# A change to a kernel

A Trainium2 kernel in raw Bass. Each change is traced through the code before it is run; then its result is given, and at the end why.

## The inputs

From the reference program:

~~~python
D_MODEL = 1024
BATCH = 1
SEQ = 512
DEPTH = 2
GRID_W = 64
CTX_LEN = 256
EPS = 1e-6
CONV_K = 3
DN_HEADS = 4
DN_DK = 128
DN_DV = 128
DN_DIRS = 2
DN_CHUNK = 64
ATT_HEADS = 8
ATT_KV_HEADS = 2
ATT_HD = 64
ATT_GROUPS = ATT_HEADS // ATT_KV_HEADS
Q_BLOCK = 128
ROPE_THETA = 10000.0
ROPE_AXIS_DIM = ATT_HD // 2
SC_DIM = D_MODEL
D_FF = 2816
N_EVEN = (DEPTH + 1) // 2
N_ODD = DEPTH // 2
DN_K_W = DN_HEADS * DN_DK
DN_V_W = DN_HEADS * DN_DV
DN_SCAL_W = DN_DIRS * DN_HEADS
ATT_Q_W = ATT_HEADS * ATT_HD
ATT_KV_W = ATT_KV_HEADS * ATT_HD
OFF_DN_K = 0
OFF_DN_V = OFF_DN_K + DN_K_W
OFF_DN_ALPHA = OFF_DN_V + DN_V_W
OFF_DN_BETA = OFF_DN_ALPHA + DN_SCAL_W
OFF_ATT_K = OFF_DN_BETA + DN_SCAL_W
OFF_ATT_V = OFF_ATT_K + ATT_KV_W
KV_COLS = OFF_ATT_V + ATT_KV_W
QO_DN_Q = 0
QO_DN_G = QO_DN_Q + DN_K_W
QO_ATT_Q = QO_DN_G + DN_V_W
Q_COLS = QO_ATT_Q + ATT_Q_W
PROJ_COLS = KV_COLS + Q_COLS
MIX_W = DN_V_W + ATT_Q_W
kernel_name = 'hybrid_deltanet_gqa_shortconv_dit_trunk'
~~~

The reference program's inputs, by name, type and shape:

~~~text
x: float32 [1, 512, 1024]
c: float32 [1, 1024]
ctx: float32 [1, 256, 1024]
c_ctx: float32 [1024]
mod_w: float32 [2, 1024, 6144]
mod_b: float32 [2, 6144]
norm_mix_pre: float32 [2, 1024]
norm_mix_post: float32 [2, 1024]
norm_ffn_pre: float32 [2, 1024]
norm_ffn_post: float32 [2, 1024]
hyb_w_in: float32 [1, 1024, 2832]
hyb_w_out: float32 [1, 1024, 1024]
dn_conv_w: float32 [1, 3, 1536]
dn_a_log: float32 [1, 2, 4]
dn_dt_bias: float32 [1, 2, 4]
dn_out_norm: float32 [1, 128]
att_q_norm: float32 [1, 64]
att_k_norm: float32 [1, 64]
sc_w_in: float32 [1, 1024, 3072]
sc_conv_w: float32 [1, 3, 1024]
sc_w_out: float32 [1, 1024, 1024]
ffn_w_up: float32 [2, 1024, 5632]
ffn_conv_w: float32 [2, 3, 2816]
ffn_w_down: float32 [2, 2816, 1024]
~~~

## The kernel

This version passes the check below. Parts that the changes do not touch are left out, as marked.

~~~python
import numpy as np
from contextlib import ExitStack
import concourse.bass as bass
from concourse import mybir
F32 = mybir.dt.float32
F32R = mybir.dt.float32r
ALU = mybir.AluOpType
ACT = mybir.ActivationFunctionType
AX = mybir.AxisListType
P = 128
D_MODEL, SEQ, CTX = 1024, 512, 256
ALL = CTX + SEQ
EPS = 1e-6
KC = D_MODEL // P
# ... lines 15 to 20 left out
NT = ALL // P
NTC = CTX // P
NL = NT - NTC
# ... lines 24 to 34 left out
UW = 256
# ... lines 36 to 41 left out
def hybrid_trunk(nc, A, out):
    ctx = ExitStack()
    with ctx:
        base = [(nc.sbuf_base + 31) // 32 * 32]
        end = nc.sbuf_usable_end
        def place(name, cols, dt=F32, at=None):
            off = base[0] if at is None else at
            t = nc.alloc_sbuf_tensor_at(name, [P, cols], dt, offset=off)
            if at is None:
                base[0] += (cols * 4 + 31) // 32 * 32
            assert off + cols * 4 <= end, (name, off + cols * 4, end)
# ... lines 53 to 72 left out
        K = 1024
        def region(name, cols, at, dt=F32):
            return place(name, cols, dt, R + int(at * K))
        h_hi = view(region("h_hi", KC * SEQ, 88, F32R), "p (c t) -> p c t", t=SEQ)
        h_lo = view(region("h_lo", KC * SEQ, 104, F32R), "p (c t) -> p c t", t=SEQ)
        qy, qz, qx = ([region(f"sum_{n}{i}", SEQ, 104 + 4 * k + 2 * i) for i in range(2)] for k, n in enumerate("yzx"))
        acc_y, acc_z = (region(f"sum_acc_{n}", SEQ, 116 + 2 * k) for k, n in enumerate("yz"))
        xT = view(region("xT", NL * D_MODEL, 104), "p (n c) -> p n c", c=D_MODEL)
        zT = x[:, :, :].rearrange("p c t -> p (c t)").rearrange("p (n c) -> p n c", c=D_MODEL)
        y = view(region("y", KC * SEQ, 88), "p (c t) -> p c t", t=SEQ)
        mid_hi = view(region("mid_hi", FC * SEQ, 0, F32R), "p (c t) -> p c t", t=SEQ)
        mid_lo = view(region("mid_lo", FC * SEQ, 44, F32R), "p (c t) -> p c t", t=SEQ)
        mix_hi = view(region("mix_hi", KC * SEQ, 0, F32R), "p (c t) -> p c t", t=SEQ)
        mix_lo = view(region("mix_lo", KC * SEQ, 16, F32R), "p (c t) -> p c t", t=SEQ)
        cv = view(region("cv", KC * SEQ, 32), "p (c t) -> p c t", t=SEQ)
        xin = view(region("xin", NL * D_MODEL, 0), "p (n c) -> p n c", c=D_MODEL)
        cin = view(region("cin", NTC * D_MODEL, 16), "p (n c) -> p n c", c=D_MODEL)
        vrow = view(region("vrow", 5 * P, 24), "p (k n) -> p k n", n=P)
        ctmp = [region(f"ctmp{i}", CTX, 48 + i) for i in range(4)]
        mraw_a = [place(f"mod_raw_a{i}", 16 * P, F32, a0) for i, a0 in
                  enumerate([ring_at + KC * UW * 4 * j for j in range(2, 6)] + [R + j * K for j in (32, 40, 96, 104)])]
        mod_row = region("mod_row", 16 * P, 88)
        mraw_c = [view(place(f"mod_raw_c{i}", KC * UW, F32, ring_at + KC * UW * 4 * i), "p (k n) -> p k n", n=UW)
                  for i in range(MSLOTS)]
        mraw_e = [view(place(f"mod_raw_e{i}", KC * UW, F32, a0), "p (k n) -> p k n", n=UW)
                  for i, a0 in enumerate((tmp_at, R + 73 * K))]
        mraw_f = [view(region(f"mod_raw_f{i}", KC * UW, 72 + 8 * i), "p (k n) -> p k n", n=UW) for i in range(2)]
        mraw_s = [view(region(f"mod_raw_s{i}", KC * UW, 48 + 8 * i), "p (k n) -> p k n", n=UW) for i in range(4)]
        fsum = view(region("late_sums", 6 * UW, 120), "p (j n) -> p j n", n=UW)
        ssum = view(region("late_sums2", 6 * UW, 80), "p (j n) -> p j n", n=UW)
        macc = view(region("mod_sums", 6 * UW, 81), "p (j n) -> p j n", n=UW)
        hc_hi = view(region("hc_hi", KC * CTX, 57, F32R), "p (c t) -> p c t", t=CTX)
        hc_lo = view(region("hc_lo", KC * CTX, 65, F32R), "p (c t) -> p c t", t=CTX)
        xc = view(region("xc", KC * CTX, 73), "p (c t) -> p c t", t=CTX)
        kT = view(region("kT", HEADS * ALL, 0), "p (h t) -> p h t", t=ALL)
        qT = view(region("qT", HEADS * SEQ, 12), "p (h t) -> p h t", t=SEQ)
        vT = view(region("vT", HEADS * ALL, 20), "p (h t) -> p h t", t=ALL)
        gT = view(region("gT", HEADS * SEQ, 32), "p (h t) -> p h t", t=SEQ)
        aq = view(region("aq", HEADS * SEQ, 40), "p (h t) -> p h t", t=SEQ)
        ak = region("ak", ALL, 48)
# ... lines 113 to 119 stand in the diff
        oT = view(place("oT", HEADS * SEQ, F32, slot_at[2]), "p (h t) -> p h t", t=SEQ)
        S = [view(region(f"S{d}", HEADS * P, 65 + 2 * d), "p (h t) -> p h t", t=P) for d in range(2)]
        smallv = view(region("dn_small", 8 * NT * 8, 69), "p (k n c) -> p k n c", k=8, c=8)
        abt = view(region("abt", NT * 16, 70.5), "p (n c) -> p n c", c=16)
        alog = region("alog", 16, 87)
        heads = lambda t: view(t, "p (h t) -> p h t", t=P)
        L = [heads(place(f"dn_l{k}", HEADS * P, F32, slot_at[2 + k // 4] + 2 * K * (k % 4))) for k in range(2 * NT)]
        rvb = [heads(place(f"dn_r{d}", HEADS * P, F32, slot_at[5] + 2 * K * d)) for d in range(2)]
        vnb = [heads(place(f"dn_vn{d}", HEADS * P, F32, slot_at[5] + 2 * K * (2 + d))) for d in range(2)]
        prod = region("sub_prod", 256, 54)
        kd = [heads(region(f"dn_kd{d}", HEADS * P, a0)) for d, a0 in enumerate((55, 62))]
        XT = [[heads(region(f"dn_xt{d}{i}", HEADS * P, a0)) for i, a0 in enumerate(at)] for d, at in enumerate(((71, 73), (81,)))]
        X = [[heads(region(f"dn_x{d}{i}", HEADS * P, a0)) for i, a0 in enumerate(at)] for d, at in enumerate(((75,), (77, 79)))]
        zs = [heads(region(f"dn_zs{d}", HEADS * P, 83 + 2 * d)) for d in range(2)]
        gat = [region(f"blocks{g}", B32 * B32, 88 + 8 * g) for g in range(2)]
        fin = [region(f"blocksT{g}", B32 * B32, 92 + 8 * g) for g in range(2)]
        tinv = region("blocks_inv", B32 * B32, 104)
        tb = [heads(region(f"dn_tb{d}", HEADS * P, 108 + 2 * d)) for d in range(2)]
        qg = [heads(region(f"dn_qg{d}", HEADS * P, 112 + 2 * d)) for d in range(2)]
        kg = [heads(region(f"dn_kg{d}", HEADS * P, 116 + 2 * d)) for d in range(2)]
        z64 = [view(region(f"dn_z64{d}", HEADS * H64, 120 + d), "p (h t) -> p h t", t=H64) for d in range(2)]
        low32 = lambda t, h: t[:, h, :].rearrange("p (r x) -> p r x", r=2)[:, :, 0:B32]
        high32 = lambda t, h: t[:, h, :].rearrange("p (r x) -> p r x", r=2)[:, :, B32:H64]
        all_low32 = lambda t: t[:, :, :].rearrange("p h (r x) -> p h r x", r=2)[:, :, :, 0:B32]
        all_high32 = lambda t: t[:, :, :].rearrange("p h (r x) -> p h r x", r=2)[:, :, :, B32:H64]
        XT_of = lambda k: XT[k % 2][k // 2 % len(XT[k % 2])]
        X_of = lambda k: X[k % 2][k // 2 % len(X[k % 2])]
        flat = lambda t: t[:, :, :].rearrange("p h t -> p (h t)")
        PTh = [view(region(f"PTh{i}", NT * SEQ, a0, F32R), "p (n t) -> p n t", t=SEQ) for i, a0 in enumerate((88, 57))]
        PTl = [view(region(f"PTl{i}", NT * SEQ, a0, F32R), "p (n t) -> p n t", t=SEQ) for i, a0 in enumerate((100, 69))]
        prob = [region(f"prob{i}", ALL, a0) for i, a0 in enumerate((81, 84, 54))]
        stat = region("att_stat", 4 * 32, 112)
        Vh = view(region("Vh", NT * P, 114, F32R), "p (n t) -> p n t", t=P)
        Vl = view(region("Vl", NT * P, 117, F32R), "p (n t) -> p n t", t=P)
        PS = ctx.enter_context(nc.psum_tensor("ps", [P, 8 * 512], F32))
        def bank(b, n=512, o=0):
            return PS[:, b * 512 + o:b * 512 + o + n]
        sems = {}
        def sem(name):
            if name not in sems:
                sems[name] = ctx.enter_context(nc.semaphore(name))
            return sems[name]
# ... lines 162 to 218 left out
        wh = [view(t, "p (k n) -> p k n", n=UW) for t in whi]
        wl = [view(t, "p (k n) -> p k n", n=UW) for t in wlo]
        f32 = lambda a: a.bitcast(F32)
        R1C, R2C, SXX, SU, SV = (dev[:, 2 * NL + NL * i:3 * NL + NL * i] for i in range(5))
        ACC, TURNED = KC - 1, len(TURN_AT)
        def yz_adds(j, t):
            return 2 * (ACC - 1) * j + (2 if j < 3 else 1) * t
        def xz_count(j, t):
            return (KC + ACC - 1) * j + t + 1 + min(max(t - 1, 0), ACC - 1)
        def out_base(j):
            return (0, 4, 4, 0)[j]
        def up_base(f, par):
            return 4 * ((par + f) % 2)
        def spare(j):
            return 4 - out_base(j)
        def sum_bank(j, q):
            return spare(j) + (2 if q else 3)
        def norm_sums(j, q):
            return bank(sum_bank(j, q), NL, NL * q)
        def bc(a, n):
            return a.unsqueeze(2).to_broadcast([a.shape[0], a.shape[1], n])
        def bh(a, n):
            return a.unsqueeze(1).to_broadcast([a.shape[0], n, a.shape[1]])
        EVENTS = [(u, stream, r) for u in range(U_WOUT) for stream in (("ctx", "lat") if u < 6 else ("lat",))
                  for r in range(1 if u == 5 else 2)]
        EV = {(u, stream): n + 1 for n, (u, stream, r) in enumerate(EVENTS)}
        EV_LAT = [n + 1 for n, (u, stream, r) in enumerate(EVENTS) if stream == "lat"]
        LAT_BANK = {e[::2]: n % 4 for n, e in enumerate(e for e in EVENTS if e[1] == "lat")}
        N_CONV = 20
        def hyb_bank(u, stream, r):
            return bank(4 + u % 2, CTX, r * CTX) if stream == "ctx" else bank(LAT_BANK[u, r])
        def conv_jobs(u):
            if u < 4 or u in (6, 7):
                kind, first = (kT, 0) if u < 2 else (vT, 4) if u < 4 else (qT, 8)
                for stream in ("ctx", "lat") if u < 4 else ("lat",):
                    for r in range(2):
                        hd = 2 * (u % 2) + r
                        cols = slice(0, SEQ) if u > 4 else slice(0, CTX) if stream == "ctx" else slice(CTX, ALL)
                        yield stream, r, kind[:, hd, cols], hyb_bank(u, stream, r), first + hd
        items = ([(kT[:, h, :], ALL) for h in range(HEADS)] + [(qT[:, h, :], SEQ) for h in range(HEADS)]
                 + [(aq[:, h, :], SEQ) for h in range(HEADS)] + [(ak[:, :], ALL)])
# ... lines 260 to 265 stand in the diff
            return e * NT + j if e < 4 else 4 * NT + (e - 4) * NL + j if e < 8 else 4 * (NT + NL) + 2 * (NL * (e - 8) + j)
        item_cols = [slice(0, 4 * NT), slice(4 * NT, 4 * (NT + NL)), slice(4 * (NT + NL), 4 * (NT + NL) + 8 * NL + 2 * NT)]
        def att_part(l):
            if l < 4:
                return aq[:, l, :], item_col(8 + l, 0), vec[:, 0, V_QN:V_QN + 1]
            cols, j = ((slice(CTX, ALL), NTC), (slice(0, CTX), 0))[l - 4]
            return ak[:, cols], item_col(12, j), vec[:, 0, V_KN:V_KN + 1]
        def rope_tile(e):
            return aq[:, e, :] if e < 4 else ak[:, CTX:ALL]
        block = ctx.enter_context(nc.Block())
        @block.sync
        def _(sp):
            w_in = A["hyb_w_in"][0].rearrange("(k p) n -> p k n", p=P)
            w_out = A["hyb_w_out"][0]
            sc_in = A["sc_w_in"][0].rearrange("(k p) n -> p k n", p=P)
            sc_out = A["sc_w_out"][0].rearrange("(k p) n -> p k n", p=P)
            up = [A["ffn_w_up"][f].rearrange("(k p) n -> p k n", p=P) for f in range(2)]
            down = [A["ffn_w_down"][f].rearrange("(k p) n -> p k n", p=P) for f in range(2)]
            sp.dma_start(const[:, 0:2, :].rearrange("p k n -> p (k n)"), A["const"][:, 0:2 * P]).then_inc(sem("const_in"), 16)
            sp.dma_start(vrow[V_C:V_C + KC, 0, :], A["c"].rearrange("l (c p) -> (l c) p", p=P)).then_inc(sem("c_in"), 16)
            sp.dma_start(vrow[V_CCTX:V_CCTX + KC, 0, :], A["c_ctx"].rearrange("(c p) -> c p", p=P)).then_inc(sem("c_in"), 16)
            def mod_source(j):
                layer, part = divmod(8 + j, MODS // 2)
                return A["mod_w"][layer].rearrange("(k p) n -> p k n", p=P)[:, :, part * UW:(part + 1) * UW]
            def load_early(j):
                if j == 0:
                    sp.wait_ge(sem("h"), 2 * KC)
                elif j >= 2:
                    sp.wait_ge(sem("mod_acc"), acc_c(j - 2))
                sp.dma_start(mraw_e[j % 2][:, :, :], mod_source(j)).then_inc(sem(f"mod_e{j % 2}"), 16)
            def load_mod_pair(j):
                s, users = slot_of(j), slot_users(j)
                if users and users[-1] >= LATE:
                    sp.wait_ge(sem("late"), late_sums(users[-1]))
                elif users:
                    sp.wait_ge(sem("mod_done"), 2 * (users[-1] + 1))
                elif s == 3:
                    sp.wait_ge(sem("Z"), 4 * NT)
                elif s == 5:
                    sp.wait_ge(sem("o"), 8)
                    sp.wait_ge(sem("S"), 2 * NT - 2)
# ... lines 307 to 311 left out
            def raw_free(u):
                sp.wait_ge(sem("w_lo"), cnt(u - 1))
            for k in range(KC):
                if k == 4:
                    sp.dma_start(cin[:, :, :], A["ctx"][0].rearrange("(n p) c -> p n c", p=P)).then_inc(sem("ctx_in"), 16)
                    sp.dma_start(xin[:, :, :], A["x"][0].rearrange("(n p) c -> p n c", p=P)).then_inc(sem("x_in"), 16)
                sp.dma_start(mraw_a[k][:, :], A["mod_w"][0][k * P:(k + 1) * P, 0:16 * P]).then_inc(sem(MOD_IN[k]), 16)
            for u in range(2):
                sp.dma_start(rv[u][:, :, :], w_in[:, :, u * UW:(u + 1) * UW]).then_inc(sem(f"w_raw{u}"), 16)
            sp.dma_start(const[:, 2:, :].rearrange("p k n -> p (k n)"), A["const"][:, 2 * P:]).then_inc(sem("const_rest"), 16)
            sp.dma_start(alog[:, 0:8], A["dn_a_log"][0].rearrange("d h -> (d h)").unsqueeze(0).to_broadcast([P, 8])).then_inc(sem("gate_in"), 16)
            sp.dma_start(alog[:, 8:16], A["dn_dt_bias"][0].rearrange("d h -> (d h)").unsqueeze(0).to_broadcast([P, 8])).then_inc(sem("gate_in"), 16)
            for u in range(2, 12):
                s = u % 2
                if u == 4:
                    sp.wait_ge(sem("h"), 2 * KC)
                raw_free(u)
                if u < 4:
                    sp.dma_start(rv[s][:, :, :], w_in[:, :, u * UW:(u + 1) * UW]).then_inc(sem(f"w_raw{s}"), 16)
                elif u == 4:
                    sp.dma_start(rv[s][:, :, :], w_in[:, :, O_AK:O_AK + UW]).then_inc(sem(f"w_raw{s}"), 16)
                elif u == 5:
                    sp.dma_start(rv[s][:, :, 0:P], w_in[:, :, O_ALPHA:O_ALPHA + P]).then_inc(sem(f"w_raw{s}"), 16)
                elif u < 8:
                    sp.dma_start(rv[s][:, :, :], w_in[:, :, O_Q + (u - 6) * UW:O_Q + (u - 5) * UW]).then_inc(sem(f"w_raw{s}"), 16)
                elif u < 10:
                    sp.dma_start(rv[s][:, :, :], w_in[:, :, O_G + (u - 8) * UW:O_G + (u - 7) * UW]).then_inc(sem(f"w_raw{s}"), 16)
                else:
                    for r in range(2):
                        for a in range(2):
                            o, to = O_AQ + a * 4 * HD + (2 * (u - 10) + r) * HD, r * P + a * HD
                            sp.dma_start(rv[s][:, :, to:to + HD], w_in[:, :, o:o + HD]).then_inc(sem(f"w_raw{s}"), 16)
                for j in early_at(u - 2):
                    load_early(j)
            def load_wout(u):
                s, q = u % 2, u - U_WOUT
                raw_free(u)
                cols = slice(q * UW, (q + 1) * UW)
                sp.dma_start(rv[s][:, 0:4, :], w_out[0:512, cols].rearrange("(k p) n -> p k n", p=P)).then_inc(sem(f"w_raw{s}"), 16)
                for a in range(2):
                    part = w_out[512 + 256 * a:768 + 256 * a, cols]
                    sp.dma_start(rv[s][HD * a:HD * (a + 1), 4:8, :], part.rearrange("(t p) n -> p t n", p=HD)).then_inc(sem(f"w_raw{s}"), 16)
            sp.wait_ge(sem("tile"), 2 * U_WOUT)
            sp.dma_start(cosT[:, :], A["cos"]).then_inc(sem("rope_in"), 16)
            sp.dma_start(sinT[:, :], A["sin"]).then_inc(sem("rope_in"), 16)
            for u in range(U_WOUT - 2, U_WOUT + 2):
                for j in early_at(u):
                    load_early(j)
            load_wout(12)
            for j in range(ATT0, LATE):
                load_mod_pair(j)
            sp.wait_ge(sem("mod_done"), 2 * LATE)
            load_wout(13)
            for j in range(LATE, LATE + 2):
                load_mod_pair(j)
            load_wout(14)
            load_wout(15)
            def ffn_loads(f, U_UP, U_DOWN):
                def upb(i):
                    for part in range(2):
                        u = 2 * i + (U_UP + part)
                        raw_free(u)
                        o = i * UW
                        sp.dma_start(rv[part][:, :, :], up[f][:, :, bass.ds(o + part * D_FF, UW)]).then_inc(sem(f"w_raw{part}"), 16)
                if f == 0:
                    for i in range(7):
                        upb(i)
                        if i >= 3:
                            load_mod_pair(LATE + i - 1)
                rep(sp, FC // 2, upb, skip=7 if f == 0 else 0)
                def downb(i):
                    for q in range(6):
                        u = 6 * i + (U_DOWN + q)
                        k0, nk = DCH[q % 3]
                        raw_free(u)
                        o = i * (2 * UW) + (q // 3) * UW
                        sp.dma_start(rv[q % 2][:, 0:nk, :], down[f][:, k0:k0 + nk, bass.ds(o, UW)]).then_inc(sem(f"w_raw{q % 2}"), 16)
                rep(sp, 2, downb)
            ffn_loads(0, U_UP0, U_DOWN0)
            def load_sc_in(p):
                u = U_SCIN + p
                o = (p // 2) * UW + (1 + p % 2) * D_MODEL if p < 8 else (p - 8) * UW
                raw_free(u)
                sp.dma_start(rv[u % 2][:, :, :], sc_in[:, :, o:o + UW]).then_inc(sem(f"w_raw{u % 2}"), 16)
            for p in range(12):
                load_sc_in(p)
                if p >= 2 and p - 2 < PAIRS - SC0:
                    load_mod_pair(SC0 + p - 2)
            load_mod_pair(SC0 + 10)
            def sqb(src, U0):
                def body(i):
# ... lines 403 to 413 left out
        def _(pe):
            mm, tr = nc.tensor.matmul, nc.tensor.transpose
            def mm3(dst, cols, nk, xh, xl, s, k0=0, first=True, last=True, between=None):
                for k in range(nk):
                    if between:
                        next(between, None)
                    hi, lo = cols(wh, k), cols(wl, k)
                    mm(dst, hi, xh[:, k0 + k, :], start=first and k == 0, stop=False)
                    mm(dst, hi, xl[:, k0 + k, :], start=False, stop=False)
                    i = mm(dst, lo, xh[:, k0 + k, :], start=False, stop=last and k == nk - 1)
                return i
            def mm3_first(banks, s, xh, xl, h_count, names, shared=False):
                for k in range(KC):
                    pe.wait_ge(sem("h"), h_count + k + 1)
                    for r, b in enumerate(banks):
# ... lines 429 to 479 left out
                    i = tr(bank(4 + c // 2 % 2, P, (c % 2) * CTX + n * P), cin[:, n, c * P:(c + 1) * P], ident)
                if c % 2:
                    i.then_inc(sem("xT"), 1)
            pe.wait_ge(sem("x_in"), 16)
            for c in range(KC):
                if c == 0:
                    pe.wait_ge(sem("cev"), KC // 2 - 1)
                if c == 1:
                    pe.wait_ge(sem("cev"), KC // 2)
                if c >= 2:
                    pe.wait_ge(sem("xev"), c - 1)
                for n in range(NL):
                    i = tr(bank(4 + c % 2, P, n * P), xin[:, n, c * P:(c + 1) * P], ident)
                i.then_inc(sem("xT"), 1)
                if c == 4:
                    mod_rows(4)
                if c == 6:
                    mod_rows(5)
            pe.wait_ge(sem("vec_in"), 16 * 14)
            for k, r in enumerate(V_ROWS):
                i = tr(bank(7 if k < 4 else 6, r, P * (k % 4)), vrow[0:r, k, :], const[0:r, C_ID, 0:r])
            i.then_inc(sem("vecT"), 1)
            mod_rows(6)
            pe.wait_ge(sem("vec"), 1)
            pe.wait_ge(sem("xev"), KC)
            post_stat(0, CTX, 5)
            mod_rows(7)
            post_stat(1, SEQ, 7)
            pe.wait_ge(sem("mrow"), 4)
            for m in range(16):
                i = tr(bank(0, 2, 2 * m), mod_row[0:2, m * P:(m + 1) * P], const[0:2, C_ID, 0:2])
            i.then_inc(sem("mod_a"), 1)
            def item_stat(e):
                for _ in item_columns(e):
                    pass
            def item_columns(e):
                g = item_group(e)
                pe.wait_ge(sem("nsq"), e + 1)
                if e == 4:
                    pe.wait_ge(sem("abt"), 1)
                if e == 8:
# ... lines 521 to 527 stand in the diff
                    yield
            def unit_columns(u):
                for j in early_at(u - 3):
                    pe.wait_ge(sem("mod_acc"), acc_c(j))
# ... lines 532 to 538 stand in the diff
            mm3_first([bank(4, CTX, r * CTX) for r in range(2)], 0, hc_hi, hc_lo, 0, (None, "ctx_tile"), True)
            mm3_first([bank(r) for r in range(2)], 0, h_hi, h_lo, KC, ("tile", "tile"))
            for u in range(1, U_WOUT):
                s = u % 2
                tiles = 1 if u == 5 else 2
                cols = lambda w, k, r: w[s][:, k, r * P:(r + 1) * P]
                pe.wait_ge(sem("w_lo"), u + 1)
                if u < 6:
                    if u >= 2:
                        pe.wait_ge(sem("ev"), cnt(EV[u - 2, "ctx"]))
                    for r in range(tiles):
                        i = mm3(bank(4 + u % 2, CTX, r * CTX), lambda w, k: cols(w, k, r), KC, hc_hi, hc_lo, s)
                    i.then_inc(sem("ctx_tile" if u < 5 else "tile"), 1)
                small = unit_columns(u)
# ... lines 553 to 559 stand in the diff
                    pass
                if u == 7:
                    pe.wait_ge(sem("ev"), EV[5, "lat"])
                    for n in range(NT):
                        i = tr(bank(4, 16, 16 * n), ab[0:16, n * P:(n + 1) * P], const[0:16, C_ID, 0:16])
                    i.then_inc(sem("abT"), 1)
                if u == 10:
                    pe.wait_ge(sem("const_rest"), 16)
                    pe.wait_ge(sem("g"), 1)
                    gm = smallv[:, 0].rearrange("p n c -> p (n c)")
                    for j, w in enumerate((C(C_TRI), C(C_TRI + 1), ones)):
                        i = mm(bank(5, 8 * NT, 64 * j), w, gm, start=True, stop=True)
                    i.then_inc(sem("gsum"), 1)
            def item_rows(e):
                n = items[e][1]
                b = 2 * (e % 2)
                pe.wait_ge(sem("nrc"), item_group(e) + 1)
                pe.wait_ge(sem("nrm"), cnt(e - 1))
                for j in range(n // P):
                    c0 = item_col(e, j)
                    i = mm(bank(b, P, j * P), nsm[:, c0:c0 + 1].to_broadcast([P, P]), ident, start=True, stop=True)
                i.then_inc(sem("nrow"), 1)
            def att_rows(l):
                t, c0, _ = att_part(l)
                pe.wait_ge(sem("nrc"), 3)
                pe.wait_ge(sem("nrm"), 8 + l)
                for j in range(t.shape[1] // P):
                    for half in range(2):
                        c = c0 + 2 * j + half
                        i = mm(bank(6, P, j * P)[HD * half:HD * (half + 1)], nsm[:, c:c + 1].to_broadcast([P, HD]),
# ... lines 590 to 595 stand in the diff
                item_stat(e)
            for e in range(4, 8):
                item_rows(e)
            for u in range(U_WOUT - 3, U_WOUT + 3):
                mod_columns(early_at(u))
            def gate_rows(k, b):
                d, n = k % 2, CHUNK_ORDER[k % 2][k // 2]
                for h in range(HEADS):
                    i = mm(bank(b, P, h * P), smallv[:, 0, n, 4 * d + h:4 * d + h + 1].to_broadcast([P, P]),
                           C(C_TRI + d), start=True, stop=True)
                return i
            def chunk(k):
                n = CHUNK_ORDER[k % 2][k // 2]
                return slice(n * P, (n + 1) * P)
            def coupling(k):
                b = 2 * (k % 3)
                if k >= 3:
                    pe.wait_ge(sem("E"), k - 2)
                    pe.wait_ge(sem("M"), k - 2)
                gate_rows(k, b).then_inc(sem("gc"), 1)
                for h in range(HEADS):
                    i = mm(bank(b + 1, P, h * P), kT[:, h, chunk(k)], kT[:, h, chunk(k)], start=True, stop=True)
                i.then_inc(sem("gc"), 1)
            def turned_product(k, level):
                d = k % 2
                if level == 0:
                    pe.wait_ge(sem("ex"), 4 * (k // 2) + 1 + d)
                    if k >= 2:
                        pe.wait_ge(sem("zs"), z_count(k // 2 - 1, 1, d))
                    else:
                        pe.wait_ge(sem("M"), 2 * NT)
                else:
                    pe.wait_ge(sem("Xa"), 2 * k + 1)
                for h in range(HEADS):
                    b = bank(2 * d + 1, H64, h * H64)
                    if level == 0:
                        i = mm(b, L[k][:, h, :], high32(XT_of(k), h), start=True, stop=True)
                    else:
                        i = mm(b[0:H64], L[k][:, h, 0:H64], XT_of(k)[:, h, H64:P], start=True, stop=True)
                i.then_inc(sem("Z"), 1)
# ... lines 636 to 674 left out
                    pe.wait_ge(sem("S"), k - 1)
# ... lines 676 to 727 left out
                pe.wait_ge(sem("S"), k - 1)
# ... lines 729 to 814 left out
            pe.wait_ge(sem("on"), 2 * HEADS)
# ... lines 816 to 833 left out
            def first_pair(b0, U, h_count, b_warm, lag=3):
                def k_tile(part, k):
                    for r in range(2):
                        b, hi, lo = bank(b0 + 2 * part + r), *(w[part][:, k, r * P:(r + 1) * P] for w in (wh, wl))
                        mm(b, hi, h_hi[:, k, :], start=k == 0, stop=False)
                        mm(b, hi, h_lo[:, k, :], start=False, stop=False)
                        i = mm(b, lo, h_hi[:, k, :], start=False, stop=k == KC - 1)
# ... lines 841 to 872 left out
            def last_tile(j, dst, cols, nk, xh, xl, s, k0=0, first=True, hook=None):
                def part(a, b):
                    for k in range(a, b):
                        hi, lo = cols(wh, k), cols(wl, k)
# ... lines 877 to 890 left out
            def out_units(u0, j, ready, count):
                b0 = out_base(j)
                for u in range(4):
# ... lines 894 to 911 left out
                    for r in range(2):
# ... lines 913 to 919 left out
                        if t < KC - 1:
                            i = mm3(bank(b0 + t % 4), tcol(r), KC, mix_hi, mix_lo, s)
# ... lines 922 to 936 left out
            def ffn(f, U_UP, U_DOWN):
                j = 2 * f + 1
                def up_pair(i, par, j0, first=False):
# ... lines 940 to 943 left out
                    for part in range(2):
                        slot[0] = part
                        pe.wait_ge(sem("w_lo"), 2 * i + (U_UP + 2 * j0 + part + 1))
                        for r in range(2):
                            pe.wait_ge(sem(("g" if part else "c3") + "_free"), cnt(2 * i + (FC * f + 2 * j0 + r - 3)))
                            mm3(bank(b0 + 2 * part + r), tcol(r), KC, h_hi, h_lo, part).then_inc(sem("tile"), 1)
# ... lines 950 to 956 left out
                for i in range(2):
                    for q in range(6):
# ... lines 959 to 966 left out
                        for r in range(2):
# ... lines 968 to 974 left out
                            else:
                                m = mm3(b, tcol(r), nk, mid_hi, mid_lo, q % 2, k0, q % 3 == 0, q % 3 == 2)
# ... lines 977 to 1002 left out
            def cx(i, par, j0):
# ... lines 1004 to 1007 left out
                for part in range(2):
                    slot[0] = part
                    pe.wait_ge(sem("w_lo"), 2 * i + (U_SCIN + 2 * j0 + part + 1))
                    for r in range(2):
                        pe.wait_ge(sem("scu" if part else "scc"), cnt(2 * i + (2 * j0 + r - 3)))
                        mm3(bank(b0 + 2 * part + r), tcol(r), KC, h_hi, h_lo, part).then_inc(sem("tile"), 1)
# ... lines 1014 to 1018 left out
            def gate_b(i):
                for s in range(2):
                    slot[0] = s
                    pe.wait_ge(sem("w_lo"), 2 * i + (U_SCIN + 8 + s + 1))
                    for r in range(2):
                        pe.wait_ge(sem("scb"), cnt(4 * i + (2 * s + r - 3)))
                        mm3(bank(4 + 2 * s + r), tcol(r), KC, h_hi, h_lo, s).then_inc(sem("tile"), 1)
# ... lines 1026 to 1032 left out
        def _(act):
# ... lines 1034 to 1037 left out
            def first_squares(idx, src, n, waits):
                for c in range(KC):
# ... lines 1040 to 1042 left out
                    nc.scalar.activation((tmp if idx else ctmp)[c % 2][:, 0:n], src(c), ACT.Square).then_inc(sem("sq"), 1)
            def deviation(idx, n):
                act.wait_ge(sem("stat"), idx + 1)
                cols = slice(NL * idx, NL * idx + n // P)
                nc.scalar.activation(dev[:, cols], bank(6)[:, cols], ACT.Sqrt, scale=1.0 / D_MODEL,
                                     bias=eps[:, :]).then_inc(sem("sd"), 1)
            def h_high(hb, out_, n, shift):
                for c in range(KC):
                    act.wait_ge(sem("t"), KC * hb + c + 1)
                    nc.scalar.activation(out_[:, c, :], (ctmp if hb == 0 else tmp)[c % 2][:, 0:n], ACT.Identity, bias=shift(c)).then_inc(sem("h_hi"), 1)
            def mod_copy(n):
                act.wait_ge(sem("mod_a"), KC)
                nc.scalar.activation(mod_row[0:2, n * SEQ:(n + 1) * SEQ], bank(n)[0:2], ACT.Copy).then_inc(sem("mrow"), 1)
            act.wait_ge(sem("cT"), 1)
            for w in range(2):
                nc.scalar.activation(cvec[:, :, w], bank(6, KC, P + KC * w), ACT.Silu).then_inc(sem("cvec"), 1)
            rows = lambda a: a.rearrange("l (c p) -> (l c) p", p=P)
            for k, r, a in ((0, V_MIXPRE, rows(A["norm_mix_pre"])), (0, V_MIXPOST, rows(A["norm_mix_post"])),
                            (0, V_FFNPRE, rows(A["norm_ffn_pre"])), (0, V_FFNPOST, rows(A["norm_ffn_post"])),
                            (0, V_DNOUT, A["dn_out_norm"]), (0, V_SCCONV, rows(A["sc_conv_w"][0])),
                            (1, 0, rows(A["mod_b"])), (2, 0, rows(A["dn_conv_w"][0])),
                            (3, 0, rows(A["ffn_conv_w"][0])), (4, 0, rows(A["ffn_conv_w"][1]))):
                act.dma_start(vrow[r:r + a.shape[0], k, :], a).then_inc(sem("vec_in"), 16)
            for half in range(2):
                act.dma_start(vrow[V_QN:V_QN + 1, 0, half * HD:(half + 1) * HD], A["att_q_norm"]).then_inc(sem("vec_in"), 16)
                act.dma_start(vrow[V_KN:V_KN + 1, 0, half * HD:(half + 1) * HD], A["att_k_norm"]).then_inc(sem("vec_in"), 16)
            first_squares(0, lambda c: xc[:, c, :], CTX, lambda c: act.wait_ge(sem("cev"), c // 2 + 1))
            first_squares(1, lambda c: x[:, c, :], SEQ, lambda c: act.wait_ge(sem("xev"), c + 1))
            act.wait_ge(sem("mod_a"), 4)
            split_hi(0, 0)
            deviation(0, CTX)
            deviation(1, SEQ)
            mod_copy(2)
            mod_copy(3)
            split_hi(1, 1)
            h_high(0, hc_hi, CTX, lambda c: modv[:, 0, c, 1:2])
            h_high(1, h_hi, SEQ, lambda c: modv[:, 0, c, 0:1])
            def products(slot):
                for k in range(KC):
                    i = nc.scalar.activation(slot[:, k, :], slot[:, k, :], ACT.Copy, scale=cvec[:, k, 0:1])
                i.then_inc(sem("mod_prod"), 1)
            def early_products(u):
                for j in early_at(u):
                    if j % 2 == 0:
                        act.wait_ge(sem("mod_e0"), 16 * (j // 2 + 1))
# ... lines 1088 to 1096 stand in the diff
                                     scale=1.0 / HD if g == 2 else 1.0, bias=eps[:, :]).then_inc(sem("nsd"), 1)
            dnw = lambda k, j: vec[:, 2, 12 * k + j:12 * k + j + 1]
            for u in range(U_WOUT):
                act.wait_ge(sem("tile"), 2 * u + 2)
                if u + 2 < U_WOUT:
                    split_hi(u + 2, u % 2)
                jobs = list(conv_jobs(u))
                for stream, r, dst, ps, j in jobs:
                    if stream == "ctx":
                        act.wait_ge(sem("ctx_tile"), u + 1)
                    else:
                        act.wait_ge(sem("tile"), 2 * u + r + 1)
                    nc.scalar.activation(dst, ps, ACT.Copy, scale=dnw(1, j)).then_inc(sem("cv1"), 1)
                for stream, r, dst, _, _ in jobs:
                    act.wait_ge(sem("ev"), EVENTS.index((u, stream, r)) + 1)
                    nc.scalar.activation(dst, dst, ACT.Silu).then_inc(sem("cvs"), 1)
                if u in (8, 9):
                    for r in range(2):
                        hd = 2 * (u - 8) + r
                        act.wait_ge(sem("ev"), EVENTS.index((u, "lat", r)) + 1)
                        nc.scalar.activation(gT[:, hd, :], gT[:, hd, :], ACT.Silu).then_inc(sem("gate"), 1)
                if u == 8:
                    z, e1 = smallv[:, 7], smallv[:, 6]
                    act.wait_ge(sem("abt"), 1)
                    nc.scalar.activation(smallv[:, 1], abt[:, :, 8:16], ACT.Sigmoid).then_inc(sem("beta"), 1)
                    act.wait_ge(sem("z"), 1)
                    nc.scalar.activation(e1, z, ACT.Abs).then_inc(sem("gate_a"), 1)
                    act.wait_ge(sem("gate_a"), 1)
                    nc.scalar.activation(e1, e1, ACT.Exp, scale=-1.0).then_inc(sem("gate_a"), 1)
                    act.wait_ge(sem("gate_in"), 32)
                    nc.scalar.activation(alog[:, 0:8], alog[:, 0:8], ACT.Exp).then_inc(sem("gate_a"), 1)
                    act.wait_ge(sem("gate_a"), 2)
                    nc.scalar.activation(e1, e1, ACT.Ln, bias=const[:, C_ONE, 0:1]).then_inc(sem("gate_a"), 1)
                if u == 10:
                    group_sd(0)
                for e in ITEMS_IN.get(u, ()):
                    if e < 4:
                        act.wait_ge(sem("cvs"), 8)
                    elif e < 8:
                        act.wait_ge(sem("cvs"), N_CONV)
                    else:
                        act.wait_ge(sem("ev"), EV[10, "lat"])
# ... lines 1139 to 1189 left out
            for h in range(HEADS):
                nc.scalar.activation(tmp[h][:, :], oT[:, h, :], ACT.Square).then_inc(sem("osq"), 1)
# ... lines 1192 to 1195 left out
            nc.scalar.activation(Vh[:, :, :].rearrange("p n t -> p (n t)"), bank(4, ALL), ACT.Copy).then_inc(sem("osd"), 1)
            for h in range(HEADS):
                act.wait_ge(sem("on"), 2 * h + 2)
                nc.scalar.activation(mix_hi[:, h, :], oT[:, h, :], ACT.Copy).then_inc(sem("on_hi"), 1)
            NQ = SEQ // P
            def turn_hi(i):
# ... lines 1202 to 1205 left out
                nc.scalar.activation(PTh[hh % 2][:, :, qt * P:(qt + 1) * P], bank(4, ALL).rearrange("p (n t) -> p n t", t=P), ACT.Copy).then_inc(sem("PTh"), 1)
# ... lines 1207 to 1211 left out
            for i in range(A_HEADS * NQ + NQ + 2):
                if 2 <= i < A_HEADS * NQ + 2:
                    turn_hi(i - 2)
                if i < A_HEADS * NQ:
                    act.wait_ge(sem("mx"), 2 * i + 2)
                    act.wait_ge(sem("Ptr"), cnt(i - 2))
                    nc.scalar.activation(prob[i % 3][:, :], bank(2 * (i % 2), ALL), ACT.Exp, scale=HD ** -0.5,
# ... lines 1219 to 1230 left out
            def y_squares(j, t):
                b = bank(out_base(j) + t % 4)
                if j == 3:
                    if t >= 3:
                        act.wait_ge(sem("ya"), yz_adds(j, t - 2))
                    nc.scalar.activation((tmp[t % 2] if t else tmp[2])[:, :], b, ACT.Square).then_inc(sem("ysq"), 1)
# ... lines 1237 to 1239 left out
                nc.scalar.activation((qy[t % 2] if t else acc_y)[:, :], b, ACT.Square).then_inc(sem("ysq"), 1)
                act.wait_ge(sem("yev"), KC * j + t + 1)
                nc.scalar.activation((qz[t % 2] if t else acc_z)[:, :], y[:, t, :], ACT.Square).then_inc(sem("zsq"), 1)
# ... lines 1243 to 1253 left out
            def boundary(j, u, hb, shift):
                act.wait_ge(sem("stat"), 2 * j + 3)
                nc.scalar.activation(R1C, norm_sums(j, 0), ACT.Sqrt, scale=1.0 / D_MODEL, bias=eps[:, :]).then_inc(sem("sd"), 1)
                if j < 3:
# ... lines 1258 to 1260 left out
                    h_high(hb, h_hi, SEQ, shift)
# ... lines 1262 to 1343 left out
        def _(dve):
# ... lines 1345 to 1348 left out
            def rstd(idx, n):
                dve.wait_ge(sem("sd"), idx + 1)
                cols = slice(NL * idx, NL * idx + n // P)
                V.reciprocal(dev[:, cols], dev[:, cols]).then_inc(sem("rstd"), 1)
            def apply_pre(hb, X, t4, row, n, pre, shift, hi, lo):
                def low(c):
                    dve.wait_ge(sem("h_hi"), KC * hb + c + 1)
# ... lines 1356 to 1373 left out
            for k, r in enumerate(V_ROWS):
# ... lines 1375 to 1398 left out
            apply_pre(1, lambda c: x[:, c, :], tmp, bank(7), SEQ, 0, lambda c: modv[:, 0, c, 0:1], h_hi, h_lo)
            def recip(g):
                dve.wait_ge(sem("nsd"), g + 1)
# ... lines 1402 to 1409 left out
            for u in range(U_WOUT):
# ... lines 1411 to 1413 left out
                for stream in ("ctx", "lat"):
# ... lines 1415 to 1427 left out
                if not jobs:
                    for e in EVENTS:
# ... lines 1430 to 1432 left out
                        cols = slice(0, CTX) if stream == "ctx" else slice(CTX, ALL)
# ... lines 1434 to 1438 left out
                        if u == 4:
                            dst = (ak, av)[r][:, cols]
                        elif u == 5:
                            dst, ps = ab[0:16, cols], ps[0:16]
# ... lines 1443 to 1497 left out
            def rope(l):
                if l < 5:
# ... lines 1500 to 1503 left out
                    V.tensor_tensor(b, b, sinT[:, :], ALU.mult).then_inc(sem("shuf"), 1)
# ... lines 1505 to 1508 left out
            dve.wait_ge(sem("rope_in"), 32)
# ... lines 1510 to 1589 left out
                    dve.wait_ge(sem("S"), k - 1)
# ... lines 1591 to 1594 left out
                i.then_inc(sem("S"), 1)
# ... lines 1596 to 1699 left out
            V.tensor_tensor(Vl[:, :, :].rearrange("p n t -> p (n t)"), bank(4, ALL),
# ... lines 1701 to 1704 left out
                                           in1=bank(h), op0=ALU.mult, op1=ALU.mult).then_inc(sem("on"), 1)
                dve.wait_ge(sem("on"), 2 * h + 1)
                V.tensor_tensor(oT[:, h, :], oT[:, h, :], gT[:, h, :], ALU.mult).then_inc(sem("on"), 1)
# ... lines 1708 to 1716 left out
            def turn_lo(i):
# ... lines 1718 to 1720 left out
                V.tensor_tensor(PTl[hh % 2][:, :, dst], bank(4, ALL).rearrange("p (n t) -> p n t", t=P),
# ... lines 1722 to 1727 left out
            for i in range(A_HEADS * NQ + NQ + 2):
                if i < A_HEADS * NQ:
                    dve.wait_ge(sem("sc"), i + 1)
                    V.tensor_reduce(stat[:, i:i + 1], bank(2 * (i % 2), ALL), AX.X, ALU.max).then_inc(sem("mx"), 1)
# ... lines 1732 to 1763 left out
            def boundary(j, u, pre, hb, shift):
# ... lines 1765 to 1786 left out
                def low(c):
                    dve.wait_ge(sem("h_hi"), KC * hb + c + 1)
                    V.scalar_tensor_tensor(out=h_lo[:, c, :], in0=tmp[c % 2][:, :], scalar=shift(c),
                                           in1=f32(h_hi[:, c, :]), op0=ALU.add, op1=ALU.subtract).then_inc(sem("h"), 1)
# ... lines 1791 to 1908 left out
        def _(pool):
# ... lines 1910 to 1938 left out
            pool.wait_ge(sem("rope_in"), 32)
# ... lines 1940 to 1986 left out
            for s in range(-1, NT):
# ... lines 1988 to 1994 left out
                if 0 <= s < 5:
                    pool.wait_ge(sem("shuf"), 2 * s + 1)
                    G.tensor_tensor(rope_tile(s), rope_tile(s), cosT[:, :], ALU.mult).then_inc(sem("rcos"), 1)
# ... lines 1998 to 2023 left out
def constants():
# ... lines 2025 to 2039 left out
    cos = np.cos(ang).T[pair].astype(np.float32)
    sin = np.sin(ang).T[pair].astype(np.float32) * np.where(i % 2 == 0, -1, 1).astype(np.float32)[:, None]
    return {"const": c.reshape(P, NCONST * P), "cos": np.ascontiguousarray(cos), "sin": np.ascontiguousarray(sin)}
# ... lines 2043 to 2057 left out
~~~

## The check

Each version is built for the chip and then run in the instruction-level simulator with its race detector on. The run must end, and the outputs must be finite and agree with the reference within bounds. A version can fail by a data race, a semaphore race, a deadlock, NaN or inf, wrong values, a read of memory that it has not written, or a refusal by the build. The simulator fills memory that was never written with NaN and refuses most reads of bytes that still belong to an earlier tile. The race detector takes semaphore waits and drains, with what follows from them, as order. Queue order serves between TensorE's matmuls and transposes, except in the row-tile case below; on another engine it does not order a compute instruction's write after an earlier compute instruction's read, whatever the distance. It also counts as data races, when nothing orders them, two engines on one PSUM bank and 32-partition quadrant, reads included; two matmuls from different row tiles of one tiling mode into one bank and quadrant; and two Pool instructions in which different Q7 cores both read or both write the same 16 partitions, the cores being counted from each operand's start partition. A wait on an engine's compute instruction covers its earlier compute instructions. Most reads of SBUF or PSUM bytes last written under another tensor's name are refused, padding included.

## Change 1, to the kernel above

~~~diff
--- before.py
+++ after.py
@@ -113,7 +113,7 @@
         av = region("av", ALL, 51)
         ab = region("ab", ALL, 54)
         nsm = region("item_dev", 96, 57)
-        sqt = [region(f"sqt{i}", ALL, 63 + 3 * i) for i in range(2)]
+        sqt = [region(f"sqt{i}", ALL, a0) for i, a0 in enumerate((63, 66, 58))]
         cosT = region("cosT", SEQ, 58)
         sinT = region("sinT", SEQ, 60)
         slot_at = [ring_at + KC * UW * 4 * i for i in range(MSLOTS)]
@@ -260,6 +260,7 @@
         ITEM_GROUPS = [range(0, 4), range(4, 8), range(8, 13)]
         ITEM_BANK = (6, 4, 5)
         ITEMS_IN = {6: (0,), 7: (1, 2), 8: (3,), 9: (4, 5), 10: (6, 7), 11: (8, 9)}
+        STATS_IN = {8: (0, 1), 9: (2,), 10: (3, 4), 11: (5, 6)}
         def item_group(e):
             return min(e // 4, 2)
         def item_col(e, j):
@@ -521,7 +522,7 @@
                     pe.wait_ge(sem("gcv"), 3)
                     pe.wait_ge(sem("const_rest"), 16)
                 for j in range(items[e][1] // P):
-                    i = mm(bank(ITEM_BANK[g], 1 if e < 8 else 2, item_col(e, j)), sqt[e % 2][:, j * P:(j + 1) * P],
+                    i = mm(bank(ITEM_BANK[g], 1 if e < 8 else 2, item_col(e, j)), sqt[e % 3][:, j * P:(j + 1) * P],
                            ones[:, 0:1] if e < 8 else const[:, C_BLK, 0:P:HD], start=True, stop=True)
                     if j == items[e][1] // P - 1:
                         i.then_inc(sem("nst"), 1)
@@ -532,7 +533,7 @@
                     for part in range(2):
                         mod_column(7, 16 + 2 * j + part, macc[:, j % 6, part * P:(part + 1) * P])
                         yield
-                for e in ITEMS_IN.get(u - 1, ()):
+                for e in STATS_IN.get(u, ()):
                     yield from item_columns(e)
             lat = 2
             pe.wait_ge(sem("w_lo"), 1)
@@ -553,7 +554,7 @@
                 for r in range(tiles):
                     if lat >= 4:
                         pe.wait_ge(sem("ev"), cnt(EV_LAT[lat - 4]))
-                    i = mm3(bank(lat % 4), lambda w, k: cols(w, k, r), KC, h_hi, h_lo, s, between=small if r == tiles - 1 else None)
+                    i = mm3(bank(lat % 4), lambda w, k: cols(w, k, r), KC, h_hi, h_lo, s, between=small)
                     i.then_inc(sem("tile"), 1)
                     lat += 1
                 for _ in small:
@@ -590,6 +591,7 @@
                                ident, start=True, stop=True)
                 i.then_inc(sem("nrow"), 1)
             pe.wait_ge(sem("ev"), len(EVENTS))
+            item_stat(7)
             for e in ITEM_GROUPS[2]:
                 if e < 12:
                     item_rows(e - 8)
@@ -1088,9 +1090,9 @@
                         products(mraw_e[0])
             def square(e):
                 t, n = items[e]
-                if e >= 2:
-                    act.wait_ge(sem("nst"), e - 1)
-                nc.scalar.activation(sqt[e % 2][:, 0:n], t, ACT.Square).then_inc(sem("nsq"), 1)
+                if e >= 3:
+                    act.wait_ge(sem("nst"), e - 2)
+                nc.scalar.activation(sqt[e % 3][:, 0:n], t, ACT.Square).then_inc(sem("nsq"), 1)
             def group_sd(g):
                 act.wait_ge(sem("nst"), ITEM_GROUPS[g][-1] + 1)
                 nc.scalar.activation(nsm[:, item_cols[g]], bank(ITEM_BANK[g])[:, item_cols[g]], ACT.Sqrt,
~~~

### Trace

1. The diff, hunk by hunk.
 - `sqt` grows from two buffers (63, 66) to three (63, 66, 58), each `ALL` = 768 fp32 = 3 KiB.
 - A new table `STATS_IN` appears: {8: (0,1), 9: (2,), 10: (3,4), 11: (5,6)}.
 - `item_columns` reads `sqt[e % 3]` in place of `sqt[e % 2]`.
 - `unit_columns(u)` takes its items from `STATS_IN.get(u)`, not `ITEMS_IN.get(u - 1)`.
 - `between=small` is now passed for every latent tile of a unit, not only the last.
 - `item_stat(7)` is added after `pe.wait_ge(sem("ev"), len(EVENTS))`.
 - `square(e)` writes `sqt[e % 3]` and waits `nst >= e - 2` once e >= 3.

2. Byte map of the new buffer, in KiB from R. `sqt[2]` covers 58 to 61. `nsm` has 96 columns and covers 57 to 57.375, so it is clear. `hc_hi` covers 57 to 65. `cosT` has SEQ = 512 columns and covers 58 to 60. `sinT` covers 60 to 62. So `sqt[2]` lies on `hc_hi`, on all of `cosT` and on half of `sinT`.

3. Does the first write to `sqt[2]` hit live `hc_hi`? Item 2 is the first user, squared by ScalarE at u = 7, from `ITEMS_IN` 7: (1, 2). That loop body begins with `act.wait_ge(sem("tile"), 2 * u + 2)`, which is 16. TensorE reads `hc_hi` only in `if u < 6`, and those matmuls precede tile 16. A wait on an engine's compute instruction covers its earlier compute instructions, so the overwrite is ordered.

4. Do the semaphores still move? `nst` rises once per item, in order 0, 1, 2, and so on.
 - TensorE u = 8 reads items 0 and 1 and needs `nsq` 1 and 2. ScalarE supplies these at u = 6 and u = 7, needing only tile 14 and 16.
 - u = 9 reads item 2 and needs `nsq` 3, from ScalarE u = 7.
 - ScalarE u = 8 squares item 3 and waits `nst >= 1`; TensorE u = 8 supplies it.
 - ScalarE u = 9 squares 4 (`nst >= 2`) and 5 (`nst >= 3`), from TensorE u = 8 and u = 9.
 - TensorE u = 10 reads 3 and 4, needing `nsq` 5, from ScalarE u = 9.
 - ScalarE u = 10 runs `group_sd(0)` with `nst >= 4`, then squares 6 (`nst >= 4`) and 7 (`nst >= 5`); TensorE u = 10 supplies both.
 - TensorE u = 11 reads 5 and 6, needing `nsq` 7. ScalarE u = 11 then squares 8 (`nst >= 6`) and 9 (`nst >= 7`).
No cycle appears in these lines.

5. Could `item_stat(7)`, now behind `ev = len(EVENTS)`, close a cycle? It needs `nsq` 8, from ScalarE u = 10. A cycle would need something before the last `ev` to wait on `nst` 8. The call of `group_sd(1)` and DVE's use of `recip` are in left-out lines, so this stays undecided; no printed line makes that wait.

6. Does spreading `small` over both tiles break an accumulation? The inserted matmuls go to banks 6, 4 or 7, while the running tile is in `bank(lat % 4)`, banks 0 to 3. The Trainium skill's PSUM page says `first_mm` clears bits in its own bank only, so the tile's partial sum keeps its bits. Bank 4 is first used for item 4, behind `pe.wait_ge(sem("abt"), 1)`, as before. The `mod_acc` wait in `unit_columns` moves at most one tile earlier within a unit; its products belong to unit u - 3, whose ScalarE work needs only older tiles.

7. Reuse within the three buffers: does square(e) overwrite a buffer still being read? It follows item e - 3, and `nst >= e - 2` means items 0 to e - 3 have been read. For e = 5 that is `nst >= 3`, covering item 2. For e = 8 it is `nst >= 6`, covering item 5. The count is right for sqt against sqt.

8. What about `sqt[2]` against `cosT`? Items with e % 3 == 2 are 2, 5, 8 and 11. The list `items` has `kT` at 0 to 3, `qT` at 4 to 7, `aq` at 8 to 11, `ak` at 12. Item 8 is `aq[:, 0, :]`, 512 columns, so its square writes exactly 58 to 60, the bytes of `cosT`.
 The sync queue loads the tables here:
 `sp.wait_ge(sem("tile"), 2 * U_WOUT)`
 `sp.dma_start(cosT[:, :], A["cos"]).then_inc(sem("rope_in"), 16)`
 U_WOUT is 12 by `load_wout(12)` as its first output unit and `for u in range(2, 12)`, so the DMA starts at tile 24.

9. Is item 8 finished with by tile 24? `ITEMS_IN` has 11: (8, 9), and ScalarE's u = 11 body opens by waiting for tile 2·11 + 2 = 24. So the earliest square of item 8 comes after the same value that releases the DMA. Both accesses hang from tile 24, one on ScalarE and one on a DMA from SP. The printed waits that follow on ScalarE (`ev` at EV[10, "lat"], `nst >= 6`) name nothing of `rope_in`. SP waits on neither `nsq` nor `nst` before the load.

10. Before the change `sqt` stopped at 63 and 66, above `sinT`'s end at 62, so the load needed only the `hc_hi` reads done, which tile 24 gave. With the third buffer that reasoning no longer covers 58 to 61. TensorE's read of `sqt[2]` for item 8 comes still later, after all `ev` events, and is also unordered with the DMA. Item 11 repeats the collision, as it is squared after item 8.

11. Could an unseen line order the two? The body after `act.wait_ge(sem("ev"), EV[10, "lat"])` is left out, but the diff does not touch it. Even a wait for `rope_in` would not rescue the layout: square(8) would then overwrite `cosT` before `rope_tile(s)` is multiplied by it. The opposite order would need SP to wait for the statistics, and SP's printed wait is only tile 24.

12. Which failure is met first? The write by ScalarE and the write by DMA overlap with no order on any schedule, so the detector should report at the second of the two. Reads of bytes under the wrong name, and wrong rotary values, would come later. Item 5 in the same buffer is earlier: its square precedes its TensorE columns in u = 11. With 16 insertion points per unit its four reads probably come before tile 24, but this is secondary. The forecast is a data race on 58 to 60 KiB between square(8) and the `cosT` load.

Verdict before the run: it fails with a data race (chance of passing: 4 in 100).

### Result

The version failed with a data race.

~~~text
RaceCondition: Single-core race (core 0)
WRITE(sqt2_133) without proper synchronization with prior op WRITE(cosT_134) that updates rope_in to 16, but this WRITE only waited on rope_in >= 0. The prior op is SDMA packets on HWDGE queue of SP (qSPDynamicHW) engines 0,1,2,3,4,5,6,7,8,9,10,11,12,13,14,15 (#46 on engine 0).
Prior Instruction I-264 :  SP DMACopy wait:S[tile]>=24 out=[dt.float32@cosT_134_set:[[512, 128], [1, 512]]] in=[dt.float32@in_cos_set:[[512, 128], [1, 512]]] queue=qSPDynamicHW mode=Copy oob_is_err=True cce_op=AluOpType.bypass single_packet=False ant_dge_precooked=True  update:S[rope_in]+=16
Current Instruction I-7254 : ACT Activation wait:S[nst]>=6 out=[dt.float32@sqt2_133_set:[[768, 128], [1, 512]]] in=[dt.float32@aq_126_set:[[2048, 128], [1, 512]], 0, 1, 0] func=ActivationFunctionType.Square  update:S[nsq]++1
~~~

## Trying a fix

Steps 8 to 10 found it: I-7254, waiting `nst` 6, is square(8) into `sqt[2]` at 58 KiB, and I-264, released by `tile` 24, loads `cosT` there. The buffer needs bytes outside both rotary tables; 122 to 125 avoids `h_lo` and `z64`.

~~~diff
--- before.py
+++ after.py
@@ -114,5 +114,5 @@
         ab = region("ab", ALL, 54)
         nsm = region("item_dev", 96, 57)
-        sqt = [region(f"sqt{i}", ALL, a0) for i, a0 in enumerate((63, 66, 58))]
+        sqt = [region(f"sqt{i}", ALL, a0) for i, a0 in enumerate((63, 66, 122))]
         cosT = region("cosT", SEQ, 58)
         sinT = region("sinT", SEQ, 60)
~~~

Squares 2, 5, 8 and 11 no longer share bytes with `cosT` or `sinT`. Among the printed regions only `fsum`, 120 to 126, overlaps the new place, and its late sums likely start long after item 11 is read. `fsum` already reaches 126, so space suffices. The remaining risks are an early user in left-out lines and a left-out wait on `nst` 8 that closes a cycle; both seem unlikely. Chance of passing: 83 in 100.

The patched version passed the check.

The run confirms that the third buffer at 122 cures the fault: its squares and both rotary loads now touch separate bytes, with no wait added. The version was not run on a chip. The change keeps all its parts and the early loads; the third buffer takes 3 KiB inside the place of `fsum`, so the region reaches no further than before. That the `fsum` sums start late enough, and that nothing in left-out lines uses these bytes in the meantime, were guesses at left-out lines, which the check bears out for this schedule.

## Why change 1 failed

The deciding rule, from the checker's statement, is that only semaphore waits and drains, with what follows from them, order two engines' writes to the same bytes; two releases by one count give none. Before the change `sqt` lay at 63 to 69, clear of both tables.

A chip could be harmed too. The Trainium skill's architecture page calls unsynchronised concurrent access to the same memory a real hazard, and a square landing after the load would destroy the cosines (not run).

The trace in hindsight. The forecast was right, and steps 8 and 9 decided it. Step 3 has one slip: TensorE reads `hc_hi` not only under `if u < 6` but also in the `mm3_first` call for unit 0, ahead of the loop. That read is earlier still, so the step's conclusion stands. Step 4 says that ScalarE needs "only tile 14 and 16" for items 0 to 2, but each square also waits for `cvs` 8, and the bodies of u = 6 and u = 7 first wait for `ev` on their own latent tiles; the patched run ended, so these waits close no cycle. In step 10, 63 and 66 are where the two old buffers start; they end at 69.

Step 5's doubt, that `item_stat(7)` might close a cycle, rested on left-out lines; the patched version keeps that call and ran to its end, so it closes none there. The `nst` counts of steps 4 and 7 also stand in the patched version.

Step 12's secondary worry, item 5's reads against the load, falls away with the same patch, since `sqt[2]` no longer lies under the tables. The wrong rotary values of steps 11 and 12 were not run. Step 8 inferred `U_WOUT` = 12; the wait count in the message confirms it.

To carry over. When a buffer rotation grows onto bytes that a later DMA fills, list every user of the new slot to the last item, and check that the DMA's wait covers the last write and read there, not just the old occupant's, or that any later use of the slot waits until the loaded data has been read; otherwise add the missing wait or place the slot on other bytes.
